# A change to a kernel

A Trainium2 kernel in Tile. Each change is traced through the code before it is run; then its result is given, and at the end why.

## The inputs

From the reference program:

~~~python
D_MODEL = 1024
BATCH = 1
SEQ = 2048
DEPTH = 2
CHUNK = 64
HEAD_DIM = 64
ROPE_THETA = 10000.0
EPS = 1e-6
NEG_INF = -1e30
A_Q_HEADS = 8
A_KV_HEADS = 2
A_WINDOW = 128
A_WIN_CHUNKS = A_WINDOW // CHUNK
B_HEADS = 8
B_PREV_CHUNKS = 8
B_MAX_REL = 128
C_HEADS = 8
C_V_DIM = 2 * HEAD_DIM
Q_BLOCK = 128
A_Q = A_Q_HEADS * HEAD_DIM
A_KV = A_KV_HEADS * HEAD_DIM
A_W = A_Q
B_W = B_HEADS * HEAD_DIM
EVEN_IN = A_Q + 2 * A_KV + A_W + 4 * B_W
EVEN_MIX = A_W + B_W
C_QK = C_HEADS * 2 * HEAD_DIM
C_W = C_HEADS * C_V_DIM
ODD_IN = 2 * C_QK + 2 * C_W
N_EVEN = (DEPTH + 1) // 2
N_ODD = DEPTH // 2
EVEN_SIZES = (A_Q, A_KV, A_KV, A_W, B_W, B_W, B_W, B_W)
kernel_name = "chunk_causal_hybrid_swa_relbias_diffattn"
_drawn_inputs = setup_inputs
def setup_inputs(seed: int = 0) -> dict:
    key = jax.random.key(seed)
    ks = jax.random.split(key, 24)
    f32 = jnp.float32
    def gain(k, shape):
        return jnp.ones(shape, f32) + 0.02 * jax.random.normal(k, shape, f32)
    return {
        "x": jax.random.normal(ks[0], (BATCH, SEQ, D_MODEL), f32),
        "ev_norm": gain(ks[1], (N_EVEN, D_MODEL)),
        "ev_w_in": jax.random.normal(ks[2], (N_EVEN, D_MODEL, EVEN_IN), f32) * D_MODEL ** -0.5,
        "ev_w_out": jax.random.normal(ks[3], (N_EVEN, EVEN_MIX, D_MODEL), f32) * EVEN_MIX ** -0.5,
        "ev_a_q_norm": gain(ks[4], (N_EVEN, HEAD_DIM)),
        "ev_a_k_norm": gain(ks[5], (N_EVEN, HEAD_DIM)),
        "ev_a_sinks": jax.random.normal(ks[6], (N_EVEN, A_Q_HEADS), f32),
        "ev_b_q_norm": gain(ks[7], (N_EVEN, HEAD_DIM)),
        "ev_b_k_norm": gain(ks[8], (N_EVEN, HEAD_DIM)),
        "ev_b_rel_bias": 0.5 * jax.random.normal(ks[9], (N_EVEN, B_HEADS, 2 * B_MAX_REL + 1), f32),
        "od_norm": gain(ks[10], (N_ODD, D_MODEL)),
        "od_w_in": jax.random.normal(ks[11], (N_ODD, D_MODEL, ODD_IN), f32) * D_MODEL ** -0.5,
        "od_w_out": jax.random.normal(ks[12], (N_ODD, C_W, D_MODEL), f32) * C_W ** -0.5,
        "od_q_norm": gain(ks[13], (N_ODD, HEAD_DIM)),
        "od_k_norm": gain(ks[14], (N_ODD, HEAD_DIM)),
        "od_lambda_q1": 0.1 * jax.random.normal(ks[15], (N_ODD, HEAD_DIM), f32),
        "od_lambda_k1": 0.1 * jax.random.normal(ks[16], (N_ODD, HEAD_DIM), f32),
        "od_lambda_q2": 0.1 * jax.random.normal(ks[17], (N_ODD, HEAD_DIM), f32),
        "od_lambda_k2": 0.1 * jax.random.normal(ks[18], (N_ODD, HEAD_DIM), f32),
        "od_subln": gain(ks[19], (N_ODD, C_V_DIM)),
    }
def setup_inputs(seed=0):
    import zlib
    import numpy as np
    out = dict(_drawn_inputs(seed))
    spreads = {}
    factors = {'ev_norm': 8.0,
     'ev_a_q_norm': 8.0,
     'ev_a_k_norm': 8.0,
     'ev_a_sinks': 8.0,
     'ev_b_q_norm': 8.0,
     'ev_b_k_norm': 8.0,
     'ev_b_rel_bias': 2.875,
     'od_norm': 3.695,
     'od_q_norm': 7.012,
     'od_k_norm': 7.223,
     'od_lambda_q1': 2.692,
     'od_lambda_k1': 3.707,
     'od_lambda_q2': 2.876,
     'od_lambda_k2': 5.849,
     'od_subln': 8.0}
    for name, (base, spread) in spreads.items():
        noise = np.random.default_rng([zlib.crc32(name.encode()), seed]).standard_normal(out[name].shape)
        drawn = base * np.exp(spread * noise) if base else spread * noise
        out[name] = __import__('jax').numpy.asarray(drawn.astype(out[name].dtype))
    for name, factor in factors.items():
        out[name] = (out[name] * factor).astype(out[name].dtype)
    return out
~~~

## The kernel

This version passes the check below. Parts that the changes do not touch are left out, as marked.

~~~python
import math
from itertools import islice
from contextlib import ExitStack, nullcontext
import concourse.bass as bass
import concourse.tile as tile
from concourse import mybir
from concourse.masks import make_identity
from concourse._compat import with_exitstack
F32 = mybir.dt.float32
F32R = mybir.dt.float32r
AF = mybir.ActivationFunctionType
ALU = mybir.AluOpType
AX = mybir.AxisListType
PSUM = bass.MemoryType.PSUM
DRAM = bass.MemoryType.DRAM
P = 128
S = 2048
D = 1024
KT = D // P
NTB = 4
BLK = NTB * P
NB = S // BLK
# ... lines 23 to 26 left out
def f32(ap):
    return ap.bitcast(F32)
def weave(*gens):
    live = [[g, 0, max(n, 1)] for g, n in gens]
    while live:
        st = min(live, key=lambda e: (e[1] + 1) / e[2])
        try:
            next(st[0])
            st[1] += 1
        except StopIteration:
            live.remove(st)
def pace(first, queue, side, lag, share):
    done, trailed, sided, cur, live = 0.0, 0.0, 0, None, True
    while live or cur or queue:
        if live and (done - trailed < lag() or not (cur or queue)):
            u = next(first, None)
            live = u is not None
            done += u or 0
        else:
            cur = cur or queue.pop(0)
            u = next(cur, None)
            if u is None:
                cur = None
            trailed += u or 0
        while sided < share((done + trailed) / 2) and next(side, None):
            sided += 1
    for _ in side:
        pass
def beside(*gens):
    live = list(gens)
    while live:
        went = 0
        for g in list(live):
            u = next(g, None)
            if u is None:
# ... lines 62 to 64 left out
                yield u
        if live and not went:
            yield 0
class Trunk:
    LATE = 8
    AHEAD = 2
# ... lines 71 to 78 stand in the diff
        self.scratch()
        self.constants()
    def scratch(self):
        dram = self.ctx.enter_context(self.tc.tile_pool(name="scr", bufs=1, space=DRAM))
        def d(name, shape):
            return dram.tile(shape, F32, tag=name, name=name)
        self.s0 = {
            "aqH": d("aqH", [4, P, S]), "aqL": d("aqL", [4, P, S]),
            "akH": d("akH", [1, P, S]), "akL": d("akL", [1, P, S]),
            "av": d("av", [S, 2 * 192]),
            "bqH": d("bqH", [4, P, S]), "bqL": d("bqL", [4, P, S]),
            "bkH": d("bkH", [4, P, S]), "bkL": d("bkL", [4, P, S]),
            "bv": d("bv", [S, 8 * 128]),
            "g": d("g0", [D, S]),
            "woH": d("wo0H", [KT, P, D]), "woL": d("wo0L", [KT, P, D]),
        }
        self.s1 = {
            "qH": d("qH", [8, P, S]), "qL": d("qL", [8, P, S]),
            "kH": d("kH", [8, P, S]), "kL": d("kL", [8, P, S]),
            "vH": d("vH", [S, D]), "vL": d("vL", [S, D]),
            "g": d("g1", [D, S]), "o": d("o1", [D, S]),
            "hH": d("hH", [KT, P, S]), "hL": d("hL", [KT, P, S]),
# ... lines 101 to 103 left out
        self.x1 = d("x1", [S, D])
    def constants(self):
        nc, a = self.nc, self.a
        c = self.ctx.enter_context(self.tc.tile_pool(name="const", bufs=1))
# ... lines 108 to 123 left out
    def parameters(self, tmp):
# ... lines 125 to 138 left out
        for i, n in enumerate(("q1", "k1", "q2", "k2")):
# ... lines 140 to 146 left out
    def rope_tables(self, pool, gain, scale, tag):
        nc = self.nc
        C = pool.tile([P, S // P, HD], F32, tag=tag + "C", name=tag + "C")
        Sn = pool.tile([P, S // P, HD], F32, tag=tag + "S", name=tag + "S")
        def g(lo):
            return gain[:, lo:lo + 32].unsqueeze(1).to_broadcast([P, S // P, 32])
# ... lines 153 to 175 left out
    def mm3(self, ps, aH, aL, bH, bL, first, last, after=None):
        mm = self.nc.tensor.matmul
        with self.tc.issue_after(after) if after is not None else nullcontext():
# ... lines 179 to 181 left out
    def project(self, layer):
        with ExitStack() as es:
            self._project(es, layer)
    def _project(self, es, layer):
        nc, tc, a = self.nc, self.tc, self.a
        x = a["x"] if layer == 0 else self.x1
        W = a["ev_w_in"] if layer == 0 else a["od_w_in"]
        s = self.s0 if layer == 0 else self.s1
        n = f"p{layer}"
        pool = lambda nm, bufs, **kw: es.enter_context(tc.tile_pool(name=n + nm, bufs=bufs, **kw))
        if layer == 1:
            ev = pool("ev", 2)
            wp = pool("w", 28)
            gp = pool("g", 2)
        sb = pool("sb", 2)
        sm = pool("sm", 4)
        tb = pool("tab", 1)
        st = pool("st", 3 - layer)
        xp = pool("x", 3)
# ... lines 201 to 208 stand in the diff
            chunks[0] += 1
            for part in "HL":
                if layer == 1:
                    yield wp.tile([P, 512], F32R, tag="w", name=n + "w" + part)
                elif i < 8:
                    yield self.yp.tile([P, 512], F32R, tag="y" + part, name=n + "w" + part)
                else:
                    yield self.yt.tile([P, 512], F32R, tag="yt", name=n + "w" + part)
        g_in = xp.tile([P, D], F32, tag="g_in", name=n + "g_in", bufs=1)
        nc.sync.dma_start(g_in, a["ev_norm" if layer == 0 else "od_norm"].to_broadcast([P, D]))
        tabs = {}
        def tables():
            if layer == 0:
                self.parameters(xp.tile([P, D], F32, tag="xt", name=n + "tmp"))
            self.cos = xp.tile([P, S // P, 32], F32, tag="xt", name=n + "cos")
            self.sin = xp.tile([P, S // P, 32], F32, tag="xt", name=n + "sin")
            nc.sync.dma_start(self.cos, a["cos"].rearrange("(t p) d -> p t d", p=P))
            nc.sync.dma_start(self.sin, a["sin"].rearrange("(t p) d -> p t d", p=P))
            gq, gk = ("ev_a_q_norm", "ev_a_k_norm") if layer == 0 else ("od_q_norm", "od_k_norm")
            tabs["q"] = self.rope_tables(tb, self.gain[gq], 0.125, n + "tq")
            tabs["k"] = self.rope_tables(tb, self.gain[gk], 1.0, n + "tk")
        if layer == 1:
            tables()
        if layer == 0:
# ... lines 233 to 245 left out
        def weights(c0, width, W=W, first=False):
            wH, wL = [], []
            for _ in weights_by(c0, width, W, wH, wL, first):
                pass
            return wH, wL
        def weights_by(c0, width, W, wH, wL, first=False):
            for kh in range(4):
# ... lines 253 to 256 left out
                )
                for k in range(2):
                    h, l = weight_tiles()
                    nc.scalar.activation(h[:, :width], ws[:, k, :width], AF.Copy)
                    low = nc.vector if first and k else nc.gpsimd
                    low.tensor_tensor(l[:, :width], ws[:, k, :width], f32(h[:, :width]), ALU.subtract)
# ... lines 263 to 270 stand in the diff
                xt = xp.tile([P, D], F32, tag="xt", name=n + "xt")
                nc.sync.dma_start(xt, x[t * P:(t + 1) * P, :])
                junk = xp.tile([P, D], F32, tag="vb", name=n + "junk", bufs=2 - layer)
                ss = sm.tile([P, 1], F32, tag="xss", name=n + "xss")
                nc.scalar.activation(junk, xt, AF.Square, accum_out=ss)
                r = self.rstd(sm, ss, 1, 1.0 / D, n + "x")
                nc.vector.scalar_tensor_tensor(xt, xt, r, g_in, ALU.mult, ALU.mult)
                for q in range(2):
                    ps = ptr.tile([P, 512], F32, tag="tr", name=n + "trh")
                    for k in range(4):
                        kk = q * 4 + k
                        nc.tensor.transpose(ps[:, k * P:(k + 1) * P], xt[:, kk * P:(kk + 1) * P], self.ident)
                    ps3 = ps.rearrange("p (k t) -> p k t", k=4)
                    oH = hH[:, q * 4:q * 4 + 4, j * P:(j + 1) * P]
                    oL = hL[:, q * 4:q * 4 + 4, j * P:(j + 1) * P]
                    nc.scalar.activation(oH, ps3, AF.Copy)
                    nc.vector.tensor_tensor(oL, ps3, f32(oH), ALU.subtract)
# ... lines 288 to 294 stand in the diff
            return hH, hL
        def project_tile(h, j, w, width):
            ps = pmm.tile([P, 512], F32, tag="mm", name=n + "mm")
            for k in range(KT):
                self.mm3(
# ... lines 300 to 303 left out
        def normed(ps, nh, tab, t):
# ... lines 305 to 311 left out
            xn = sb.tile([P, 512], F32, tag="xn", name=n + "xn", bufs=5)
            xv = v3(xn[:, :wd])
            nc.vector.tensor_tensor(xv, v3(ps[:, :wd]), r.unsqueeze(2).to_broadcast([P, nh, HD]), ALU.mult)
            if tab is None:
# ... lines 316 to 327 left out
        def pairs_out(xs, npair, b, o):
            for p in range(npair):
                ps = ptr.tile([P, 512], F32, tag="tr", name=n + "trq")
                for j in range(NTB):
                    nc.tensor.transpose(ps[:, j * P:(j + 1) * P], xs[j][:, p * P:(p + 1) * P], self.ident)
                eH = sb.tile([P, 512], F32R, tag="eH", name=n + "eH", bufs=3)
                eL = sb.tile([P, 512], F32R, tag="eL", name=n + "eL", bufs=3)
# ... lines 335 to 343 left out
        def split_weights(W, c0, put):
            for i in range(2):
                wH, wL = weights(c0 + 512 * i, 512, W)
                for k in range(KT):
                    put(i, k, "H", f32(wH[k]))
                    put(i, k, "L", f32(wL[k]))
                yield
        def put_gate(i, k, part, w):
            nc.sync.dma_start(
                s["wg" + part][4 * i:4 * i + 4, :, k, :].rearrange("c p d -> p c d"), w.rearrange("p (c d) -> p c d", c=4)
            )
        def put_out(i, k, part, w):
            nc.sync.dma_start(s["wo" + part][k, :, 512 * i:512 * (i + 1)], w)
        def later():
            yield from split_weights(a["ev_w_out"] if layer == 0 else a["od_w_out"], 0, put_out)
            if layer == 1:
# ... lines 360 to 377 stand in the diff
                ready = None
                if gi >= self.AHEAD:
                    next(ahead, None)
                for bi, b in enumerate(blocks):
                    if kind == "gate":
                        for c in range(4):
                            if half == 1 and gi == len(groups) - 1 and bi * 4 + c >= 8 - self.LATE:
                                self.late.append((b, c, w, h[bi], o["r0"]))
                                continue
                            ps = pmm.tile([P, 512], F32, tag="mm", name=n + "mg")
# ... lines 388 to 392 left out
                            gt = self.yp.tile([P, 512], F32, tag="xr", name=n + "gt", bufs=2)
# ... lines 394 to 402 left out
                    for j in range(NTB):
                        t = b * NTB + j
                        tok = slice(t * P, (t + 1) * P)
                        ps = project_tile(h[bi], j, w, width)
                        if kind == "qk":
                            xs.append(normed(ps, 8, o["tab"], t))
                        elif kind == "akv":
                            xs.append(normed(ps, 2, o["tab"], t))
# ... lines 411 to 416 left out
                        elif kind == "bv":
                            vt = xp.tile([P, 4, 4, HD], F32R, tag="vb", name=n + "vb", bufs=2 - layer)
# ... lines 419 to 422 left out
                        else:
                            vH = gp.tile([P, 512], F32R, tag="vH", name=n + "vH")
                            vL = gp.tile([P, 512], F32R, tag="vL", name=n + "vL")
                            nc.scalar.activation(vH, ps, AF.Copy)
                            nc.vector.tensor_tensor(vL, ps, f32(vH), ALU.subtract)
                            nc.sync.dma_start(s["vH"][tok, o["c0"]:o["c0"] + 512], f32(vH))
                            nc.sync.dma_start(s["vL"][tok, o["c0"]:o["c0"] + 512], f32(vL))
                    if xs:
                        pairs_out(xs, 4 if kind == "qk" else 1, b, o)
    def out_tile(self, y, w, j, t, c, xin, xout, sb, pmm, n, tag, xtag="xr", xbufs=None):
        nc = self.nc
        tok, cs = slice(t * P, (t + 1) * P), slice(c * 512, (c + 1) * 512)
        xr = sb.tile([P, 512], F32, tag=xtag, name=n + "xr", bufs=xbufs)
        nc.sync.dma_start(xr, xin[tok, cs])
        ps = pmm.tile([P, 512], F32, tag=tag, name=n + "om")
# ... lines 438 to 446 left out
    def layer0(self, steps=("project", "mix")):
        pool = self.tc.tile_pool
        with pool(name="big", bufs=4) as self.big, pool(name="y", bufs=8) as self.yp, pool(name="yt", bufs=10) as self.yt:
            self.late = []
# ... lines 451 to 457 left out
    def _mix0(self, es):
        nc, tc, a, s = self.nc, self.tc, self.a, self.s0
        n = "m"
        pool = lambda nm, bufs, **kw: es.enter_context(tc.tile_pool(name=n + nm, bufs=bufs, **kw))
        sm = pool("sm", 6)
        ld = pool("ld", 2)
        sb = pool("sb", 2)
        yp = self.yp
        NS, NTR, NO, NM = self.BANKS0
        pS = pool("pS", NS, space=PSUM)
        ptr = pool("ptr", NTR, space=PSUM)
        pO = pool("pO", NO, space=PSUM)
        pmm = pool("pmm", NM, space=PSUM)
        w = [[[] for _ in range(KT)] for _ in range(2)]
        def small(tag, m=1):
            return sm.tile([P, m], F32, tag=tag, name=n + tag)
        def load_q(H, L, h, b, res):
            tok = slice(b * BLK, (b + 1) * BLK)
            e = h % 2
            r = slice(e * HD, (e + 1) * HD)
            qd = ld.tile([P, BLK], F32R, tag="qd", name=n + "qd", bufs=3)
            nc.sync.dma_start(f32(qd[0:HD, :]), s[H][h // 2, r, tok])
            nc.sync.dma_start(f32(qd[HD:P, :]), s[H][h // 2, r, tok])
            ql = ld.tile([P, BLK], F32R, tag="ql", name=n + "ql", bufs=3)
            nc.sync.dma_start(f32(ql[0:HD, :]), s[L][h // 2, r, tok])
            nc.sync.dma_start(f32(ql[HD:P, :]), s[L][h // 2, r, tok])
            res["q"] = (qd, ql)
        def load_k(ks, H, L, p, row, k0, k1):
            r = slice(row * HD, (row + 1) * HD)
            nc.sync.dma_start(f32(ks[0:HD, :k1 - k0]), s[H][p, r, k0:k1])
            nc.sync.dma_start(f32(ks[HD:P, :k1 - k0]), s[L][p, r, k0:k1])
            return ks
        edge = ld.tile([P, 384], F32, tag="edge", name=n + "edge", bufs=1)
        far = ld.tile([P, 8], F32, tag="far", name=n + "far", bufs=1)
# ... lines 492 to 496 left out
        def load_group(b, g):
            k0, k1 = max(0, b * BLK - P), (b + 1) * BLK
            ks = ld.tile([P, 640], F32R, tag="ksA", name=n + "ksA", bufs=1)
            load_k(ks, "akH", "akL", 0, g, k0, k1)
            vt = ld.tile([P, 5, 192], F32R, tag="vA", name=n + "vA", bufs=1)
            nc.sync.dma_start(
                f32(vt[:, :(k1 - k0) // P, :]),
                s["av"][k0:k1, g * 192:(g + 1) * 192].rearrange("(t p) c -> p t c", p=P),
            )
            return ks, vt, k0
        def score(ps, q, j, ks, c0, c1):
            qd, ql = q
            js = slice(j * P, (j + 1) * P)
            nc.tensor.matmul(ps, qd[:, js], ks[:, c0:c1], start=True, stop=False)
            self.anchor = nc.tensor.matmul(ps, ql[:, js], ks[:, c0:c1], start=False, stop=True).ins
        def split_pt(ps, wd, tag):
            H = sb.tile([P, 512], F32R, tag="ptH", name=n + "ptH", bufs=3)
            L = sb.tile([P, 512], F32R, tag="ptL", name=n + "ptL", bufs=3)
            nc.scalar.activation(H[:, :wd], ps[:, :wd], AF.Copy)
            nc.vector.tensor_tensor(L[:, :wd], ps[:, :wd], f32(H[:, :wd]), ALU.subtract)
            return H, L
        def join(yt, O, e):
            hi = slice(e * HD, (e + 1) * HD)
            lo = slice((1 - e) * HD, (2 - e) * HD)
            tmp = sb.tile([P, BLK], F32, tag="low", name=n + "low")
            nc.scalar.activation(tmp[hi, :], O[lo, :], AF.Copy)
            nc.vector.tensor_tensor(yt[hi, :], O[hi, :], tmp[hi, :], ALU.add)
        def finish(yt, row, b):
            gt = ld.tile([P, BLK], F32, tag="gt", name=n + "gt", bufs=1)
# ... lines 526 to 528 left out
        def split_y(yt):
            yH = yp.tile([P, BLK], F32R, tag="yH", name=n + "yH")
            yL = yp.tile([P, BLK], F32R, tag="yL", name=n + "yL")
            nc.scalar.activation(yH, yt, AF.Copy)
            nc.gpsimd.tensor_tensor(yL, yt, f32(yH), ALU.subtract)
            return yH, yL
        def scores_a(h, b, res):
            g = h // 4
            load_q("aqH", "aqL", h, b, res)
            if h % 4 == 0:
                group[g] = load_group(b, g)
            ks, vt, k0 = group[g]
            nm, l, es_, r = small("anm", 4), small("al", 4), small("aes", 4), small("ar", 4)
            pt = sb.tile([P, NTB, 256], F32, tag="PA", name=n + "PA")
            for z in range(2):
                zs = slice(2 * z, 2 * z + 2)
                ps = pS.tile([P, 2, 256], F32, tag="S", name=n + "SA")
                for i in range(2):
                    j = 2 * z + i
                    c0 = (b * NTB + j - 1) * P - k0
                    lo = P if c0 < 0 else 0
                    score(ps[:, i, lo:256], res["q"], j, ks, c0 + lo, c0 + 256)
# ... lines 551 to 564 left out
            for j in range(NTB):
                nc.gpsimd.tensor_scalar(pt[:, j, :], pt[:, j, :], r[:, j:j + 1], 1.0, ALU.mult, ALU.mult)
            res.update(p=pt, v=vt, k0=k0)
            yield 0.5
        def values_a(h, b, yt, ys, res):
            pt, vt, k0 = res["p"], res["v"], res["k0"]
            e = h % 2
            O = pO.tile([P, BLK], F32, tag="O", name=n + "OA")
# ... lines 573 to 576 left out
            for u in units:
                wd = (u[2] - u[1]) * P
                if used + wd > 512:
                    banks.append(cur)
                    cur, used = [], 0
                cur.append((u, used))
                used += wd
            banks.append(cur)
            first = True
            nlast = units[-1][0]
            for bank in banks:
# ... lines 588 to 594 left out
                H, L = split_pt(tp, end, "A")
                for (kt, j0, j1), off in bank:
                    wd = (j1 - j0) * P
                    vv = vt[:, (b * NTB + kt) - k0 // P, e * HD:e * HD + P]
                    o = O[:, j0 * P:j1 * P]
                    nc.tensor.matmul(o, vv, H[:, off:off + wd], start=first, stop=False, skip_group_check=True)
                    first = False
                    nc.tensor.matmul(o, vv, L[:, off:off + wd], start=False, stop=(kt == nlast), skip_group_check=True)
                yield 3 / len(banks)
            join(yt, O, e)
            if e:
                ys[h // 2] = finish(yt, (h // 2) * P, b)
        def scores_b(h, b, res):
            k0, k1 = max(0, (b - 1) * BLK), (b + 1) * BLK
            load_q("bqH", "bqL", h, b, res)
            ks = load_k(ld.tile([P, 1024], F32R, tag="ks", name=n + "ks"), "bkH", "bkL", h // 2, h % 2, k0, k1)
            vt = ld.tile([P, 8, P], F32R, tag="v", name=n + "vB")
            nc.sync.dma_start(
                f32(vt[:, :(k1 - k0) // P, :]),
                s["bv"][k0:k1, h * P:(h + 1) * P].rearrange("(t p) c -> p t c", p=P),
            )
            bias = ld.tile([P, 256], F32, tag="bias", name=n + "bias")
# ... lines 617 to 619 left out
            probs = res["p"] = []
            res.update(v=vt, k0=k0)
            for j in range(NTB):
                t = b * NTB + j
                w0 = max(0, 4 - t) * P
                wd = 640 - w0
                kc = (t - 4) * P + w0 - k0
                pb = sb.tile([P, 640], F32, tag="PB", name=n + "PB", bufs=8)
                cuts = [(w0, 384), (384, 640)] if w0 < 384 else [(w0, 640)]
                m, nm, l, r = small("bm", 2), small("bnm"), small("bl"), small("br")
                for z, (ca, cz) in enumerate(cuts):
                    ps = pS.tile([P, 512], F32, tag="S", name=n + "SB")[:, :cz - ca]
                    score(ps, res["q"], j, ks, kc + ca - w0, kc + cz - w0)
                    by = edge[:, ca:cz] if ca < 384 else bias[:, ca - 384:cz - 384]
                    nc.vector.tensor_tensor_reduce(pb[:, ca:cz], ps, by, 1.0, NEG, ALU.add, ALU.max, m[:, z:z + 1])
# ... lines 635 to 642 left out
                probs.append(pb)
                yield 7 / 8
        def values_b(h, b, yt, ys, res):
            e = h % 2
            probs, vt, k0 = res["p"], res["v"], res["k0"]
            O = pO.tile([P, BLK], F32, tag="O", name=n + "OB")
            kts = [k for k in (0, -1, -2, -3, -4, 1, 2, 3) if b * NTB + k >= 0]
            for i, kt in enumerate(kts):
                j0, j1 = max(0, kt), min(NTB - 1, kt + 4) + 1
# ... lines 652 to 656 left out
                H, L = split_pt(tp, wd, "B")
                vv = vt[:, (b * NTB + kt) - k0 // P, :]
                o = O[:, j0 * P:j1 * P]
                nc.tensor.matmul(o, vv, H[:, :wd], start=(i == 0), stop=False, skip_group_check=True)
                nc.tensor.matmul(o, vv, L[:, :wd], start=False, stop=(i == len(kts) - 1), skip_group_check=True)
                yield 7 / len(kts)
            join(yt, O, e)
            if e:
                ys[4 + h // 2] = finish(yt, 512 + (h // 2) * P, b)
        units = [(j, c) for c in range(2) for j in range(NTB)]
        split = [[] for _ in range(NB)]
        def projected(b):
            for k in range(KT):
                split[b].append(split_y(done[b][k]))
                yield 1
# ... lines 672 to 678 stand in the diff
            ps = pmm.tile([P, BLK], F32, tag="om", name=n + "lg")
            for k in range(KT):
                self.mm3(
                    ps, wg[0][k][:, cs], wg[1][k][:, cs], h[0][:, k, :], h[1][:, k, :], k == 0, k == KT - 1, self.anchor
                )
                yield 1
            sg = yp.tile([P, BLK], F32, tag="xr", name=n + "sg", bufs=2)
            gt = yp.tile([P, BLK], F32, tag="xr", name=n + "gt", bufs=2)
# ... lines 687 to 694 left out
        def load_w(c):
            for i in range(2):
                t = self.big.tile([P, KT, BLK], F32R, tag="w", name=n + "w")
                for k in range(KT):
                    w[i][k].append(t[:, k, :])
                    loads.append((c, t[:, k, :], s["woH" if i == 0 else "woL"][k, :, c * 512:(c + 1) * 512]))
        def next_load(upto=1):
            if loads and loads[0][0] <= upto:
                _, dst, src = loads.pop(0)
                nc.sync.dma_start(f32(dst), src)
                return True
# ... lines 706 to 717 stand in the diff
                    yield from (scores_b if is_b else scores_a)(h, b, res)
                    queue.append((values_b if is_b else values_a)(h, b, yt, done[b], res))
                    next_load()
# ... lines 721 to 739 stand in the diff
            if "project" in steps:
                self.project(1)
            if "mix" in steps:
                self.mix1()
    def mix1(self):
        with ExitStack() as es:
            self._mix1(es)
    def _mix1(self, es):
        nc, tc, a, s = self.nc, self.tc, self.a, self.s1
        n = "c"
        pool = lambda nm, bufs, **kw: es.enter_context(tc.tile_pool(name=n + nm, bufs=bufs, **kw))
        ot = pool("ot", 4)
        sm = pool("sm", 8)
        ld = pool("ld", 2)
        yp = pool("y", 2 * KT)
        vp = pool("v", 4)
        pp = pool("pp", 19)
        kp = pool("kp", 4)
        sb = pool("sb", 2)
        NS, NTR, NO, NM = self.BANKS1
        pS = pool("pS", NS, space=PSUM)
        ptr = pool("ptr", NTR, space=PSUM)
        pO = pool("pO", NO, space=PSUM)
        pG = pool("pG", NM, space=PSUM)
# ... lines 764 to 767 left out
        def load_q(h, b):
            tok = slice(b * BLK, (b + 1) * BLK)
            qd = ld.tile([P, 2, BLK], F32R, tag="qd", name=n + "qd")
            ql = ld.tile([P, 2, BLK], F32R, tag="ql", name=n + "ql")
            for m in range(2):
                r = slice(m * HD, (m + 1) * HD)
                for part, q in (("qH", qd), ("qL", ql)):
                    nc.sync.dma_start(f32(q[0:HD, m, :]), s[part][h, r, tok])
                    nc.sync.dma_start(f32(q[HD:P, m, :]), s[part][h, r, tok])
            return qd, ql
        def scores(h, b, q, K, res, then):
            qd, ql = q
            us = res["u"] = []
            for j in range(NTB):
                t = b * NTB + j
# ... lines 783 to 785 left out
                js = slice(j * P, (j + 1) * P)
# ... lines 787 to 790 left out
                for m in range(2):
                    chunks = []
                    for z, (c, ce) in enumerate(cuts):
                        wd = ce - c
                        ps = pS.tile([P, 512], F32, tag="S", name=n + "S")[:, :wd]
                        kt = K[z, m]
# ... lines 797 to 801 left out
                        chunks.append((sb if m else pp).tile([P, 512], F32, tag=f"P{m}", name=n + f"P{m}", bufs=6 if m else None))
# ... lines 803 to 806 left out
                    rows.append(chunks)
# ... lines 808 to 830 left out
                us.append(rows[0])
        def values(h, b, res):
            us = res["u"]
            O = pO.tile([P, BLK], F32, tag="O", name=n + "O")
            nkt = (b + 1) * NTB
            for kt in range(nkt):
                j0 = max(0, kt - b * NTB)
                wd = (NTB - j0) * P
                tp = ptr.tile([P, 512], F32, tag="tr", name=n + "tr")
                kk = (kt % 4) * P
                for j in range(j0, NTB):
                    nc.tensor.transpose(tp[:, (j - j0) * P:(j - j0 + 1) * P], us[j][kt // 4][:, kk:kk + P], self.ident)
                H = sb.tile([P, 512], F32R, tag="ptH", name=n + "ptH", bufs=3)
                L = sb.tile([P, 512], F32R, tag="ptL", name=n + "ptL", bufs=3)
                nc.scalar.activation(H[:, :wd], tp[:, :wd], AF.Copy)
                nc.vector.tensor_tensor(L[:, :wd], tp[:, :wd], f32(H[:, :wd]), ALU.subtract)
                o = O[:, j0 * P:]
                vH, vL = (v[:, kk:kk + P] for v in res["v"][kt // 4])
                mm(o, vH, H[:, :wd], start=(kt == 0), stop=False, skip_group_check=True)
                mm(o, vL, H[:, :wd], start=False, stop=False, skip_group_check=True)
                mm(o, vH, L[:, :wd], start=False, stop=(kt == nkt - 1), skip_group_check=True)
                if kt == 2:
                    while normal:
                        normal.pop(0)()
                yield wd / P
            gate(h, b, O)
        normal, y = [], {b: {} for b in range(NB)}
        def gate(h, b, O):
            rows, tok = slice(h * P, (h + 1) * P), slice(b * BLK, (b + 1) * BLK)
# ... lines 860 to 862 left out
            nc.scalar.activation(o, O, AF.Copy)
            sq = sb.tile([P, BLK], F32, tag="sq", name=n + "sq", bufs=1)
            nc.scalar.activation(sq, o, AF.Square)
            sg = sb.tile([P, BLK], F32, tag="sg", name=n + "sg", bufs=1)
            nc.scalar.activation(sg, g, AF.Exp, scale=-1.0)
            nc.scalar.activation(sg, sg, AF.Ln, bias=self.one)
            nc.gpsimd.tensor_tensor(o, o, g, ALU.mult)
            def rest():
                ms = ptr.tile([P, BLK], F32, tag="tr", name=n + "ms")
                mm(ms, f32(self.ones), sq, start=True, stop=True)
                nc.scalar.activation(sq, ms, AF.Ln, bias=self.eps, scale=1.0 / P)
# ... lines 874 to 892 stand in the diff
        def fetch(b):
# ... lines 894 to 900 stand in the diff
                    yield 1
        def load_k(h, i, m):
            tok = slice(i * BLK, (i + 1) * BLK)
            k = kp.tile([P, BLK], F32R, tag=f"k{m}", name=n + f"k{m}")
            r, o = slice(m * HD, (m + 1) * HD), slice((1 - m) * HD, (2 - m) * HD)
            nc.sync.dma_start(f32(k[r, :]), s["kH"][h, r, tok])
            nc.sync.dma_start(f32(k[o, :]), s["kL"][h, r, tok])
            return k
        def load_v(h, i):
            tok = slice(i * BLK, (i + 1) * BLK)
            vs = []
            for part in ("vH", "vL"):
                v = vp.tile([P, BLK], F32R, tag=part, name=n + part)
                nc.sync.dma_start(
                    f32(v).rearrange("p (t c) -> p t c", t=NTB), s[part][tok, h * P:(h + 1) * P].rearrange("(t p) c -> p t c", p=P)
                )
                vs.append(v)
# ... lines 918 to 929 stand in the diff
                    for k in range(KT):
                        if k % 4 == 0:
                            w = []
                            for part in "HL":
                                t = ld.tile([P, 4, P], F32R, tag="w" + part, name=n + "w" + part, bufs=3)
                                nc.sync.dma_start(f32(t), s["wg" + part][c, :, k:k + 4, :])
# ... lines 936 to 945 stand in the diff
                    gt = ot.tile([P, BLK], F32, tag="ot", name=n + "gt")
                    nc.scalar.activation(gt, ps, AF.Copy)
                    nc.sync.dma_start(s["g"][c * P:(c + 1) * P, tok], gt)
                    yield 1
        def out_begin(b, j, c):
# ... lines 951 to 957 stand in the diff
            yH, yL = y[b][k]
            self.mm3(ps, yH[:, js], yL[:, js], *w[k], k == 0, k == KT - 1, self.anchor)
        def out_end(xr, ps, to):
# ... lines 961 to 967 stand in the diff
                    xr, ps, to = out_begin(b, j, c)
                    for k in range(KT):
                        out_step(b, j, k, ps, w)
                        if i == 0 and j == NTB - 1:
                            load_w(halves[1], k, w[k])
                        yield 1
# ... lines 974 to 979 stand in the diff
            for pl, tag in tags[0]:
                t = pl.tile([P, 2, BLK], F32R, tag=tag, name=n + "w" + tag)
                pairs.append((t[:, 0, :], t[:, 1, :]))
            for i in range(4):
                pairs.append([
                    pl.tile([P, BLK], F32R, tag=tag, name=n + "w" + tag, bufs=6 if tag == "P1" else None)
                    for pl, tag in tags[1][2 * i:2 * i + 2]
                ])
# ... lines 988 to 1023 stand in the diff
        def leave():
            while normal:
                normal.pop(0)()
# ... lines 1027 to 1036 stand in the diff
                    return n0 + (n1 - n0) * (u - u0) / (u1 - u0)
            return n1
        self.anchor = None
        pace(heads(), queue, side(), lambda: self.LAG1[at[0]], share)
@with_exitstack
def hybrid_trunk(ctx: ExitStack, tc: tile.TileContext, args, out):
# ... lines 1043 to 1045 left out
def _layout(inputs):
# ... lines 1047 to 1051 left out
    a["x"] = a["x"].reshape(S, D)
    div = (np.float64(10000.0) ** (np.arange(0, HD, 2, dtype=np.float32) / np.float32(HD)).astype(np.float64)).astype(np.float32)
    ang = np.arange(S, dtype=np.float32)[:, None] * (np.float32(1.0) / div)[None, :]
# ... lines 1055 to 1057 left out
    a["relfar"] = np.ascontiguousarray(a.pop("ev_b_rel_bias")[:, rel[0, 0]])[None, :]
    return {k: np.ascontiguousarray(v) for k, v in a.items()}
def kernel(**inputs):
    import concourse.bacc as bacc
    from concourse.bass_utils import run_bass_kernel_spmd
# ... lines 1063 to 1067 left out
    out = nc.dram_tensor("out_0_dram", (S, D), F32, kind="ExternalOutput").ap()
# ... lines 1069 to 1071 left out
    return r.results[0]["out_0_dram"].reshape(1, S, D)
~~~

## The check

Each version is built for the chip and then run in the instruction-level simulator with its race detector on. The run must end, and the outputs must be finite and agree with the reference within bounds. A version can fail by a data race, a semaphore race, a deadlock, NaN or inf, wrong values, a read of memory that it has not written, or a refusal by the build. The simulator fills memory that was never written with NaN and refuses most reads of bytes that still belong to an earlier tile. Tile gives a tile its slot at its first write; tiles of one tag take their slots in the order in which the code first writes them, while other ready work may be reordered; a deadlock over slots is found when the kernel is built.

## Change 1, to the kernel above

~~~diff
--- before.py
+++ after.py
@@ -71,8 +71,8 @@
     BANKS0, LAG0, SHARE0 = (3, 3, 1, 1), 9, 0.85
     FIN = 18
     COMB = 5
-    BANKS1, LAG1 = (4, 2, 1, 1), (20, 36, 36, 36)
-    STAGES1 = ((0, 0), (32, 45), (600, 288), (780, 360), (1000, 440), (1088, 520))
+    BANKS1, LAG1 = (4, 2, 1, 1), (30, 30, 36, 36)
+    STAGES1 = ((0, 0), (44, 84), (1088, 520))
     def __init__(self, ctx, tc, args, out):
         self.ctx, self.tc, self.nc = ctx, tc, tc.nc
         self.a, self.out = args, out
@@ -201,8 +201,8 @@
         ptr = pool("ptr", 4, space=PSUM)
         pmm = pool("pmm", 4, space=PSUM)
         chunks = [0]
-        def hidden_tile(part, b):
-            pl, tag = (self.big, "w") if layer == 0 else (self.hv, "h") if b % 2 else (ev, "v")
+        def hidden_tile(part, i):
+            pl, tag = (self.big, "w") if layer == 0 else (self.hv, "h") if i else (ev, "v")
             return pl.tile([P, KT, BLK], F32R, tag=tag, name=n + "h" + part)
         def weight_tiles():
             i = chunks[0] % 12 if layer == 0 else None
@@ -263,8 +263,8 @@
                     wH.append(h)
                     wL.append(l)
                 yield
-        def hidden(b, between=()):
-            hH, hL = hidden_tile("H", b), hidden_tile("L", b)
+        def hidden(b, i, between=()):
+            hH, hL = hidden_tile("H", i), hidden_tile("L", i)
             between = iter(between)
             for j in range(NTB):
                 t = b * NTB + j
@@ -288,7 +288,7 @@
                 next(between, None)
             for _ in between:
                 pass
-            if layer == 1 and b < NB - 1:
+            if layer == 1 and b:
                 tok = slice(b * BLK, (b + 1) * BLK)
                 nc.sync.dma_start(s["hH"][:, :, tok].rearrange("k p t -> p k t"), f32(hH))
                 nc.sync.dma_start(s["hL"][:, :, tok].rearrange("k p t -> p k t"), f32(hL))
@@ -360,18 +360,18 @@
                 yield from split_weights(W, 3072, put_gate)
         ahead = later()
         for half in range(2):
-            blocks = (2 * half, 2 * half + 1)
+            blocks = (NB - 1 - 2 * half, NB - 2 - 2 * half)
             ready = None
             if half == 0 and layer == 0:
                 ready = [], []
                 by = weights_by(groups[0][1], groups[0][2], W, *ready, first=True)
                 next(by)
-                h = [hidden(blocks[0], by)]
+                h = [hidden(blocks[0], 0, by)]
             else:
-                h = [hidden(blocks[0])]
+                h = [hidden(blocks[0], 0)]
             if not tabs:
                 tables()
-            h.append(hidden(blocks[1]))
+            h.append(hidden(blocks[1], 1))
             self.last_hidden = h[1]
             for gi, (kind, c0, width, o) in enumerate(groups):
                 w = ready or weights(c0, width)
@@ -672,7 +672,7 @@
             for j, c in units:
                 while next_load(c):
                     pass
-                pm, tag = (pO, "O") if b == NB - 1 and j % 2 else (pmm, "om")
+                pm, tag = (pO, "O") if b == 0 and j % 2 else (pmm, "om")
                 yield from self.out_tile(split[b], w, j, b * NTB + j, c, a["x"], self.x1, yp, pm, n, tag, xbufs=2)
         def late_gate(b, c, wg, h, r0):
             cs = slice(c * P, (c + 1) * P)
@@ -706,12 +706,12 @@
         self.anchor = None
         queue, done = [], [{} for _ in range(NB)]
         def heads():
-            for b in range(NB):
+            for b in reversed(range(NB)):
                 for i in range(16):
                     p, e, is_b = i // 4, i % 2, (i // 2) % 2
                     h = 2 * p + e
                     if e == 0:
-                        while b and len(split[b - 1]) < min(8, i // 2 - 1):
+                        while b < NB - 1 and len(split[b + 1]) < min(8, i // 2 - 1):
                             next(side)
                         yt = self.yt.tile([P, BLK], F32, tag="yt", name=n + "yt")
                     res = {}
@@ -721,19 +721,19 @@
         def outs():
             for half in range(2):
                 for unit in self.late:
-                    if unit[0] == NB - 2 + half:
+                    if unit[0] == 1 - half:
                         for u in late_gate(*unit):
                             next_load()
                             yield u
                 load_w(half)
-            for b in range(NB - 1):
+            for b in reversed(range(1, NB)):
                 while len(done[b]) < 8:
                     yield 0
                 yield from projected(b)
         side = outs()
         pace(heads(), queue, side, lambda: self.LAG0, lambda u: u * self.SHARE0)
         self.anchor = None
-        weave((projected(NB - 1), 1))
+        weave((projected(0), 1))
     def layer1(self, steps=("project", "mix")):
         pool = self.tc.tile_pool
         with pool(name="hv", bufs=2) as self.hv:
@@ -874,19 +874,19 @@
                 nc.vector.scalar_tensor_tensor(sg, sq, 0.5, sg, ALU.mult, ALU.add)
                 nc.scalar.activation(sg, sg, AF.Exp, scale=-1.0)
                 nc.vector.scalar_tensor_tensor(o, o, self.sub, sg, ALU.mult, ALU.mult)
-                if b in (0, NB - 1):
+                if b == 0 or (h, b) in place:
                     split(h, b, o)
                 else:
                     nc.sync.dma_start(s["o"][rows, tok], o)
                 ended.add((h, b))
             normal.append(rest)
-        def y_tile(b):
-            if b:
-                return yp.tile([P, BLK], F32R, tag="y", name=n + "y")
-            pl, tag = late.pop(0)
-            return pl.tile([P, BLK], F32R, tag=tag, name=n + "y" + tag, bufs=3 if pl is ld else None)
+        def y_tiles(h, b):
+            if (h, b) not in place:
+                return [yp.tile([P, BLK], F32R, tag="y", name=n + "y") for _ in range(2)]
+            pl, tags = place[h, b]
+            return [pl.tile([P, BLK], F32R, tag=t, name=n + "y" + t, bufs=3 if pl is ld else None) for t in tags]
         def split(h, b, o):
-            yH, yL = y_tile(b), y_tile(b)
+            yH, yL = y_tiles(h, b)
             nc.scalar.activation(yH, o, AF.Copy)
             nc.gpsimd.tensor_tensor(yL, o, f32(yH), ALU.subtract)
             y[b][h] = yH, yL
@@ -894,7 +894,7 @@
             for h in range(8):
                 while (h, b) not in ended:
                     yield 0
-                if b < NB - 1:
+                if h not in y[b]:
                     o = ot.tile([P, BLK], F32, tag="ot", name=n + "oy")
                     nc.sync.dma_start(o, s["o"][h * P:(h + 1) * P, b * BLK:(b + 1) * BLK])
                     split(h, b, o)
@@ -918,12 +918,12 @@
             return vs
         room = self.last_hidden
         ended = set()
-        late = [(ld, "wH"), (ld, "wL")] * 3 + [(kp, "k0"), (kp, "k1"), (vp, "vH"), (vp, "vL")] * 2 + [(pp, "P0")] * 2
+        place = {(h, NB - 1): (ld, ("wH", "wL")) if h < 3 else (kp, ("k0", "k1")) for h in (0, 1, 2, 6, 7)}
         def load_w(c, k, to):
             for part, t in zip("HL", to):
                 nc.sync.dma_start(f32(t), s["wo" + part][k, :, c * 512:(c + 1) * 512])
         def gates():
-            for b in reversed(range(NB)):
+            for b in range(NB):
                 tok = slice(b * BLK, (b + 1) * BLK)
                 for c in range(8):
                     ps = pG.tile([P, BLK], F32, tag="G", name=n + "G")
@@ -936,10 +936,10 @@
                                 w.append(t)
                         hH, hL = (room[i][:, k, :] for i in range(2))
                         self.mm3(ps, w[0][:, k % 4, :], w[1][:, k % 4, :], hH, hL, k == 0, k == KT - 1, self.anchor)
-                        if c == 7 and b:
-                            before = slice((b - 1) * BLK, b * BLK)
-                            nc.sync.dma_start(f32(hH), s["hH"][k, :, before])
-                            nc.sync.dma_start(f32(hL), s["hL"][k, :, before])
+                        if c == 7 and b < NB - 1:
+                            after = slice((b + 1) * BLK, (b + 2) * BLK)
+                            nc.sync.dma_start(f32(hH), s["hH"][k, :, after])
+                            nc.sync.dma_start(f32(hL), s["hL"][k, :, after])
                         elif c == 7:
                             load_w(0, k, (hH, hL))
                         yield 1
@@ -951,7 +951,7 @@
             rows, cols = slice((b * NTB + j) * P, (b * NTB + j + 1) * P), slice(c * 512, (c + 1) * 512)
             xr = ot.tile([P, BLK], F32, tag="ot", name=n + "xr")
             nc.sync.dma_start(xr, self.x1[rows, cols])
-            pl, tag = (pG, "G") if b else (pS, "S")
+            pl, tag = (pG, "G") if b < NB - 1 else (pS, "S")
             return xr, pl.tile([P, 512], F32, tag=tag, name=n + "om"), self.out[rows, cols]
         def out_step(b, j, k, ps, w):
             js = slice(j * P, (j + 1) * P)
@@ -961,7 +961,7 @@
             nc.vector.tensor_tensor(xr, ps, xr, ALU.add)
             nc.sync.dma_start(to, xr)
         def projected(b):
-            halves = (0, 1) if b % 2 else (1, 0)
+            halves = (1, 0) if b % 2 else (0, 1)
             w = [(room[0][:, k, :], room[1][:, k, :]) for k in range(KT)]
             for i, c in enumerate(halves):
                 for j in range(NTB):
@@ -974,6 +974,7 @@
                     out_end(xr, ps, to)
                     yield 1
         def projected_last():
+            b = NB - 1
             w = [(room[0][:, k, :], room[1][:, k, :]) for k in range(KT)], []
             tags = [(ld, "qd"), (ld, "ql")] * 2, [(sb, "P1")] * 6 + [(kp, "k0"), (kp, "k1")]
             pairs = []
@@ -988,36 +989,44 @@
             for k in range(KT):
                 load_w(0, k, pairs[k])
             for c, w in ((1, w[0]), (0, pairs)):
-                tiles = [out_begin(0, j, c) for j in range(NTB)]
+                tiles = [out_begin(b, j, c) for j in range(NTB)]
                 for k in range(KT):
-                    while (k, 0) not in ended:
+                    while (k, b) not in ended:
                         yield 0
                     for j in range(NTB):
-                        out_step(0, j, k, tiles[j][1], w)
+                        out_step(b, j, k, tiles[j][1], w)
                     yield 1
                 for t in tiles:
                     out_end(*t)
         queue = []
         at = [NB - 1]
         def heads():
-            order = [(h, b) for b in reversed(range(NB)) for h in range(8)]
-            q, K = load_q(*order[0]), {(i, m): load_k(0, i, m) for m in range(2) for i in range(NB)}
+            order = [(h, b) for h in range(8) for b in range(2)] + [(h, b) for b in range(2, NB) for h in range(8)]
+            keys = lambda b: max(2, b + 1)
+            q, K = load_q(*order[0]), {(i, m): load_k(0, i, m) for i in range(2) for m in range(2)}
+            V = {}
             for (h, b), nxt in zip(order, order[1:] + [None]):
                 at[0] = b
-                after, res = [None, {}], {"v": []}
+                after, spare = [None, {}], NB - keys(b)
+                new = nxt and nxt[0] != h
+                if nxt and not new:
+                    after[1] = K
                 def then(j, m, z):
                     if (j, m, z) == (2, 0, 0) and nxt:
                         after[0] = load_q(*nxt)
-                    spare = NB - 1 - b
-                    if (j, z) == (1, 0) and nxt:
-                        for i in range(min(spare, nxt[1] + 1)):
+                    if (j, z) == (1, 0) and new:
+                        for i in range(min(spare, keys(nxt[1]))):
                             after[1][i, m] = load_k(nxt[0], i, m)
                     if j == NTB - 1:
-                        if nxt and z + spare <= nxt[1]:
+                        if new and z + spare < keys(nxt[1]):
                             after[1][z + spare, m] = load_k(nxt[0], z + spare, m)
-                        if m == 0:
-                            res["v"].append(load_v(h, z))
+                        if m == 0 and z not in V:
+                            V[z] = load_v(h, z)
+                res = {}
                 yield from scores(h, b, q, K, res, then)
+                res["v"] = [V[z] for z in range(b + 1)]
+                if new:
+                    V = {}
                 queue.append(values(h, b, res))
                 q, K = after
             queue.append(leave())
@@ -1027,10 +1036,9 @@
             yield 1
         def side():
             yield from gates()
-            for b in (3, 2, 1):
+            for b in range(NB):
                 yield from fetch(b)
-                yield from projected(b)
-            yield from projected_last()
+                yield from projected(b) if b < NB - 1 else projected_last()
         def share(u):
             for (u0, n0), (u1, n1) in zip(self.STAGES1, self.STAGES1[1:]):
                 if u <= u1:
~~~

### Trace

1. The hunks, in order.
- Constants: `LAG1` (30, 30, 36, 36); `STAGES1` ((0,0),(44,84),(1088,520)).
- `hidden_tile`/`hidden`: pool chosen by position `i` (tags "v", "h").
- Spill to `s["hH"/"hL"]` for b = 1..3.
- `blocks`: (3,2), then (1,0); `last_hidden` is block 0.
- Layer 0: `pO` for b == 0; `heads`, `outs`, last `projected` reversed.
- `rest`, `y_tiles`, `fetch`, `place`: which heads split at once, into tags "y", "wH/wL", "k0/k1".
- `gates` ascending, reloading b+1.
- `out_begin` banks, `halves`, `projected_last` with b = 3.
- Layer 1 `heads`: new order, K and V reuse (`kp`, `vp`).
- `side` ascending, with `fetch(3)`.

2. Hidden tiles. `i` is 0 then 1 in each half, so "v" holds blocks 3 then 1 and "h" holds 2 then 0, two tiles at a time in 2 slots. Is every reload written? `gates` starts on `room` = block 0 and reads `s["hH"][k, :, after]` for blocks 1, 2, 3; `if layer == 1 and b:` writes exactly those.

3. Layer 0 late gates. `LATE = 8` defers all of the last gate group of half 1, blocks 1 and 0. `unit[0] == 1 - half` runs block 1, then `load_w(0)` takes the two "w" slots it frees, then block 0 and `load_w(1)`. Are the gates traced before `finish` reads them? At b = 2, i = 4, `len(split[3]) < 1` drives `side` through all late gates, before blocks 1 and 0 start.

4. Can that `next(side)` spin on `yield 0`? It needs `done[3]` full at i = 4 of block 2. The printed yields (7/len(kts), 3/len(banks), 7/8, 0.5) give totals per head that do not depend on b, so by then four heads of block 2 are scored against a lag of 9. `pO` is borrowed only by `projected(0)`, which runs after `pace` has emptied the queue.

5. K by hand; `keys` = 2, 2, 3, 4; `kp` has 4 slots per tag.
- (0,0): K = chunks 0, 1; `new` False, `after[1] = K`, no load.
- (0,1): `new` True, spare 2; at j = 1 chunks 0, 1 of head 1 load, 4 live; `z + 2 < 2` is false.
- (7,1) to (0,2): chunks 0, 1 at j = 1; at j = 3, z = 0, `2 < 3` loads chunk 2 into the slot of `K[0,m]`, whose last reader is that step's matmul.
- (h,2): spare 1; chunk 0 at j = 1, chunks 1, 2 at z = 0, 1.
- (7,2) to (0,3): z = 0..2 load chunks 1..3.
- (h,3): spare 0; z = 0..3 load all four. Last: `nxt` None, nothing loads.
The lines with `cuts` and the call of `then` are left out. Every `K[z, m]` needed is present.

6. V. (h,0) loads `V[0]`; (h,1) skips it by `z not in V` and loads `V[1]`; `res["v"]` is copied before `V = {}`. `then` looks `V` up in `heads`, so it sees the rebinding. (7,1) has `nxt[0] = 0 != 7`, so block 2 starts empty. Slots: two tiles per head in 4 slots. The third load of (0,2), about 30 units in with lag 36, needs `V[0]` of head 7, last read 16 units into `values(7,1)`, which is 10 units before that point of origin; the reader is traced earlier.

7. Units. `values` yields 10, 26, 42, 58 per head; 8 × 136 = 1088 agrees with `STAGES1`. Side: `gates` 4 × 8 × 9 = 288; `projected` 2 × 4 × 9 = 72; `fetch` yields inside its `if`, so 0 for block 0 and 8 for blocks 1, 2. The sum 288 + 72 + 80 + 80 = 520 agrees as well.

8. Is `s["g"]` row h of block b written before `gate(h, b)` reads it? The write is traced by side step 72b + 9(h+1). A trailing step needs `done - trailed >= lag`.
- (0,0): trailed 10, u ≥ 25, share 47.7, need 9.
- (0,1): trailed 36, done ≥ 66, u ≥ 51, share 84 + 7 × 0.4176 = 86.9, need 81.
- (h,1): share grows 15 per head, need grows 9; (7,1): 192 against 144.
- (0,2): trailed 330, u ≥ 348, share 211, need 153.
- (0,3): trailed 682, gates finished near u = 532.
`gates` yields 1 on every step, so it never stalls. The tightest margin is six steps, and it holds.

9. "P0" chunks, 19 slots, lag 30. Early in `values(h,1)`: 8 of its own, 4 of (h+1,0), about 4 of (h+1,1), 16 in all. Late in it: 4 + 4 + at most 8 = 16. Room remains.

10. "y" slots. Block 0 splits directly: 8 × 2 = 16 tiles in `2 * KT` = 16 slots. Blocks 1 and 2 go to `s["o"]` and take "y" only in `fetch`, traced after the previous `projected`. `h not in y[b]` is true for exactly the heads stored by the `else` branch: blocks 1, 2 and heads 3, 4, 5 of block 3. `ended.add` follows both branches.

11. `place`. Heads 0..2 of block 3 take three "wH" and three "wL" tiles, `bufs=3`, 512 elements like `[P, 4, P]`. The first is written in `values(1,3)` at kt = 2, trailed near 694, after the last gate weight load. `rest` for (6,3) runs inside `values(7,3)`, queued only after `scores(7,3)` ends, so all K readers are traced; "k0" then holds y6 H, y7 H and one weight tile, 3 of 4, and "k1" likewise. Writers are ScalarE and GpSimd into SBUF tiles, both legal.

12. Weights in `room`. After gate block 3, `load_w(0, ...)`. Block 0 uses (0,1) and leaves half 1; block 1 uses (1,0) and leaves 0; block 2 uses (0,1) and leaves 1; `projected_last` pairs `c = 1` with `room` and `c = 0` with `pairs`. Each half matches its columns.

13. `projected_last` starts after `fetch(3)` has seen (7,3) ended by `leave`, so scores are over: 2 "qd", 2 "ql", 6 "P1", 4 "S" banks of `NS = 4` and 4 "ot" tiles fit their slots. No pool changes size.

14. Weighing. No fault was found in indices, slot counts or weight halves. The riskiest new access is the read of `s["g"]` in `gate(0,1)`, closed by the stage `(44, 84)` with lag 30, giving 87 side steps against 81. A slot deadlock in omitted lines remains a lesser possibility. The forecast is that the version passes.

Verdict before the run: it passes the check (chance of passing: 84 in 100).

### Result

The version passed the check. It also gave the right result on a Trainium2 chip.

## Why change 1 passed

A near version produced NaN or inf:

~~~text
NonfiniteError: g1_76 has 65536 nan elements, 100%
~~~

From that version to this one:

~~~diff
--- before.py
+++ after.py
@@ -73,5 +73,5 @@
     COMB = 5
     BANKS1, LAG1 = (4, 2, 1, 1), (30, 30, 36, 36)
-    STAGES1 = ((0, 0), (56, 84), (1088, 520))
+    STAGES1 = ((0, 0), (44, 84), (1088, 520))
     def __init__(self, ctx, tc, args, out):
         self.ctx, self.tc, self.nc = ctx, tc, tc.nc
~~~

The weak place is the read of `s["g"]` in `gate(h, b)`. A row block is written only when `side()` has traced `nc.sync.dma_start(s["g"][c * P:(c + 1) * P, tok], gt)` in `gates()`. The rule comes from the code: `pace` advances `side` only while `sided < share(...)`, and a read traced before its write has no earlier writer to depend on.

`gates()` now starts at block 0, and `heads()` reaches block 1 second. Head 0 of block 1 is written at side step 72 + 9 = 81. `gate(0, 1)` is traced once `trailed` is 36; it runs in the trailing step after the last yield of `values`, so lag 30 gives `done` ≥ 66 and u ≥ 51. With `(44, 84)`, `share` is 84 + 7 × 436/1044 = 86.9, above 81.

The near version has `(56, 84)`: `share` is 1.5u, which is 76.5 at u = 51 and passes 80 only beyond u = 53.3. The message reports `g1_76` with 65536 NaN elements, 100%; `g1` is `s["g"]` of layer 1, and 65536 = 128 × 512, one head by one block, never written. The message does not name the block; by count, (0, 1) is the only read that can fall short: (0, 0) gets at least 38 steps against 9 needed, (1, 1) at least 98 against 90, and later heads have wider margins. The load itself is in left-out lines.

The trace in hindsight. The forecast was right. Step 8 decided it, and the near version confirms the stage `(44, 84)` as the closing line.

Step 8's "done ≥ 66, u ≥ 51" holds: `gate` follows the last yield of `values`, so its step starts at `trailed` 36; 87 steps against 81. Step 11's "y6 H, y7 H and one weight tile, 3 of 4" is established only for `tags[1]`; `tags[0]` takes none of "k0", so the count stands.

Steps 4, 5 and 9 rested on left-out lines (yields, `cuts`, `then` calls); step 8 assumed that the load of `s["g"]` stands in the left-out lines of `gate`. The build and run settle the slot-deadlock doubt of step 14.

To carry over. When a change reorders the producer and consumer of a DRAM scratch tensor that are interleaved by a pacing table, count for the earliest consumers the producer steps traced before the read and compare with the step that writes those rows.
